# A change to a kernel

A Trainium2 kernel in Tile for eight cores. Each change is traced through the code before it is run; then its result is given, and at the end why.

## The inputs

From the reference program:

~~~python
D_MODEL = 1024
BATCH = 1
SEQ = 2048
DEPTH = 1
HEAD_DIM = 64
A_HEADS = 6
A_WIDTH = A_HEADS * HEAD_DIM
DILATED_PATTERNS = ((128, 1), (512, 4), (2048, 16))
B_HEADS = 6
B_NOPE = 64
B_ROPE = 32
B_VDIM = 64
Q_RANK = 192
KV_RANK = 128
B_WIDTH = B_HEADS * B_VDIM
ROPE_THETA = 10000.0
QBLOCK = 128
C_GROUPS = 4
C_GROUP_DIM = 64
C_WIDTH = C_GROUPS * C_GROUP_DIM
CHUNK = 128
MIX_WIDTH = A_WIDTH + B_WIDTH + C_WIDTH
D_FF = 4 * D_MODEL
ALPHA = (2 * DEPTH) ** 0.25
BETA = (8 * DEPTH) ** -0.25
EPS = 1e-5
NEG_INF = -1e30
OFF_CQ = 3 * A_WIDTH
OFF_CKV = OFF_CQ + Q_RANK
OFF_KPE = OFF_CKV + KV_RANK
OFF_U = OFF_KPE + B_ROPE
OFF_V = OFF_U + C_WIDTH
P_IN = OFF_V + C_WIDTH
kernel_name = 'hybrid_dilated_mla_sgu_deepnorm_encoder'
_first_inputs = setup_float32
_narrow_inputs = setup_float32
~~~

The reference program's inputs, by name, type and shape, before any split over the cores:

~~~text
x: bfloat16 [1, 2048, 1024]
w_in: bfloat16 [1, 1024, 2016]
q_norm: bfloat16 [1, 192]
w_q_up: bfloat16 [1, 192, 576]
kv_norm: bfloat16 [1, 128]
w_kv_up: bfloat16 [1, 128, 768]
sgu_ln_g: bfloat16 [1, 256]
sgu_ln_b: bfloat16 [1, 256]
sgu_w: bfloat16 [1, 4, 128, 128]
sgu_b: bfloat16 [1, 4, 128]
mix_norm: bfloat16 [1, 1024]
w_out: bfloat16 [1, 1024, 1024]
ln1_g: bfloat16 [1, 1024]
ln1_b: bfloat16 [1, 1024]
w_ff1: bfloat16 [1, 1024, 4096]
b_ff1: bfloat16 [1, 4096]
w_ff2: bfloat16 [1, 4096, 1024]
b_ff2: bfloat16 [1, 1024]
ln2_g: bfloat16 [1, 1024]
ln2_b: bfloat16 [1, 1024]
~~~

## The kernel

This version passes the check below.

~~~python
import numpy as np
import ml_dtypes
from concourse import bass, mybir
import concourse.libnrt as libnrt
from concourse.kernels.custom_comms.operand import get_peer_info
AF = mybir.ActivationFunctionType
ALU = mybir.AluOpType
AX = mybir.AxisListType
BF = mybir.dt.bfloat16
F32 = mybir.dt.float32
ds = bass.ds
S, D, DFF = 2048, 1024, 4096
NC, TL = 8, 256
ALPHA = 2.0 ** 0.25
EPS = 1e-5
QS = 96.0 ** -0.5
SLOPES = [float(np.float32(2.0 ** (-8.0 * k / 6))) for k in range(1, 7)]
INVALID = 1e30
SHIFT = 64.0
DEN_MAX = 1e33
def input_shard_spec():
    return {"x": (None, ("core_a", "core_b", "hbm"), None)}
def _rope_table():
    inv = 10000.0 ** (-np.arange(0, 32, 2, dtype=np.float32) / np.float32(32))
    ang = np.arange(S, dtype=np.float32)[:, None] * inv[None, :].astype(np.float32)
    c, s = np.cos(ang), np.sin(ang)
    k = np.concatenate([c, c, -s, s], axis=1)
    return np.concatenate([k, k * QS], axis=1).astype(np.float32)
def _dist_table():
    out = np.full((NC, 2, 128, 832), INVALID, np.float32)
    pi = np.arange(128)
    hf, cc, mm = pi // 64, (pi % 64) // 16, pi % 16
    for c in range(NC):
        for e in range(2):
            i = 16 * mm + 4 * cc + 2 * hf + e
            kj = np.arange(384)
            off = kj[None] - 64 - i[:, None]
            kpos = TL * c - 64 + kj
            ok = (np.abs(off) <= 64) & ((kpos >= 0) & (kpos < S))[None]
            out[c, e, :, 0:384] = np.where(ok, np.abs(off), INVALID)
            l = np.arange(128)
            lq = 16 * c + mm
            off = l[None] - lq[:, None]
            for a in range(2):
                ok = (np.abs(off) <= 64) & ((cc % 2) == a)[:, None]
                out[c, e, :, 384 + 128 * a:512 + 128 * a] = np.where(ok, 16 * np.abs(off), INVALID)
            kj = np.arange(192)
            n = 4 * mm + cc
            off = kj[None] - 64 - n[:, None]
            kp = 64 * c - 64 + kj
            ok = (np.abs(off) <= 64) & ((kp >= 0) & (kp < 512))[None]
            out[c, e, :, 640:832] = np.where(ok, 4 * np.abs(off), INVALID)
    return out.astype(ml_dtypes.bfloat16)
def kernel(tc, ins, outs):
    nc = tc.nc
    G = [list(range(NC))]
    x, w_in = ins["x"][0], ins["w_in"][0]
    w_q_up, w_kv_up = ins["w_q_up"][0], ins["w_kv_up"][0]
    sgu_w, w_out = ins["sgu_w"][0], ins["w_out"][0]
    w_ff1, w_ff2 = ins["w_ff1"][0], ins["w_ff2"][0]
    out = outs[0][0]
    ident_d = nc.inline_tensor(np.eye(128).astype(ml_dtypes.bfloat16), name="ident_tab")
    rope_d = nc.inline_tensor(_rope_table(), name="rope_tab")
    dist_d = nc.inline_tensor(_dist_table(), name="dist_tab")
    qsc = np.zeros((128, 3), np.float32)
    for p in range(3):
        qsc[:64, p] = 0.125 / SLOPES[2 * p]
        qsc[64:, p] = 0.125 / SLOPES[2 * p + 1]
    qsc_d = nc.inline_tensor(qsc, name="qscale_tab")
    zero_d = nc.inline_tensor(np.zeros((TL, 384), ml_dtypes.bfloat16), name="zero_tab")
    vall = nc.dram_tensor("v_all", [10 * TL, 384], BF)
    pid = nc.sync.partition_id()
    const = tc.alloc_tile_pool(name="const", bufs=1)
    ps = tc.alloc_tile_pool(name="ps", bufs=1, space=bass.MemoryType.PSUM)
    wk = tc.alloc_tile_pool(name="wk", bufs=2)
    mem = tc.alloc_tile_pool(name="mem", bufs=1)
    def at(off, shape, name, dt=BF, bufs=1):
        return mem.tile(list(shape), dt, name=name, tag=name, offset=off, bufs=bufs)
    def tps(shape):
        return ps.tile(list(shape), BF, name="tps", tag="tps", bufs=1)
    def one(shape=(128, 512), dt=F32):
        return ps.tile(list(shape), dt, name="one", tag="one", bufs=5)
    def acc(shape, tag):
        return ps.tile(list(shape), F32, name=tag, tag=tag, bufs=1)
    K = tc.keep_in_program_order
    hold = [None]
    def sdma(out, in_):
        d = K(nc.sync.dma_start(out=out, in_=in_))
        if hold[0] is not None:
            tc.add_manual_dep(d.ins, hold[0].ins.name, mybir.DependencyInfo(mybir.DependencyClass.Sync, mybir.DependencyReason.DATA), reason="issue later")
            hold[0] = None
        return d
    def adma(out, in_):
        return K(nc.scalar.dma_start(out=out, in_=in_))
    def brow(t, key, n, dma=sdma):
        dma(t, ins[key][0:1, :].to_broadcast([128, n]))
    w_in_v = w_in.rearrange("(k p) f -> p k f", p=128)
    ident = const.tile([128, 128], BF, name="ident")
    adma(ident[:], ident_d[:, :])
    x_sb = at(130816, [128, 2, D], "x_sb", BF)
    for qt in range(2):
        sdma(x_sb[:, qt, :], x[qt * 128:(qt + 1) * 128, :])
    w_c = at(97536, [128, 8, 352], "w_c", BF)
    sdma(w_c[:, 0:4, :], w_in_v[:, 0:4, 1152:1504])
    sdma(w_c[:, 4:8, :], w_in_v[:, 4:8, 1152:1504])
    rope = const.tile([128, 2, 128], F32, name="rope")
    sdma(rope[:], rope_d[ds(pid * TL, TL), :].rearrange("(j p) f -> p j f", p=128))
    gn = const.tile([128, 320], BF, name="gn")
    brow(gn[:, 192:320], "kv_norm", 128)
    brow(gn[:, 0:192], "q_norm", 192)
    wkvu = at(181760, [128, 768], "wkvu", BF)
    sdma(wkvu[:], w_kv_up)
    w_kv_in = at(167168, [128, 8, 768], "w_kv_in", BF)
    for k in range(0, 8, 4):
        sdma(w_kv_in[:, k:k + 4, :], w_in_v[:, k:k + 4, 384:1152])
    wqu = at(179456, [96, 2, 576], "wqu", BF)
    sdma(wqu[:], w_q_up.rearrange("(k p) f -> p k f", p=96))
    kT = at(0, [128, 8, 6, TL], "kT", BF)
    w_uv = at(103168, [128, 8, 512], "w_uv", BF)
    sdma(w_uv[:], w_in_v[:, :, 1504:2016])
    sg_g = const.tile([128, 256], BF, name="sg_g")
    sg_b = const.tile([128, 256], BF, name="sg_b")
    rows = const.tile([60, 128], BF, name="rows")
    qscale = const.tile([128, 3], F32, name="qscale")
    w_qa = at(83968, [128, 8, 384], "w_qa", BF)
    sguw = at(142336, [128, 4, 128], "sguw")
    dist = at(139008, [128, 2, 832], "dist", BF)
    kall = at(43264, [128, 10, 768], "kall", BF)
    sdma(qscale[:], qsc_d[:, :])
    sdma(w_qa[:], w_in_v[:, :, 0:384])
    def late_loads(after):
        hold[0] = after
        for r0 in (0, 9 * TL):
            sdma(vall[r0:r0 + TL, :], zero_d[:, :])
        sdma(dist[:], dist_d[ds(pid, 1)].rearrange("o e p f -> p (o e) f"))
    def sgu_loads():
        sdma(rows[0:32, :], ins["b_ff1"][0].rearrange("(a b) -> a b", b=128))
        sdma(rows[32:36, :], ins["sgu_b"][0])
        for i, key in enumerate(("mix_norm", "ln1_g", "ln1_b")):
            sdma(rows[36 + 8 * i:44 + 8 * i, :], ins[key][0].rearrange("(a b) -> a b", b=128))
        sdma(sguw[:], sgu_w.rearrange("g t s -> t g s"))
        brow(sg_g[:], "sgu_ln_g", 256, sdma)
        brow(sg_b[:], "sgu_ln_b", 256, sdma)
    qT = at(126208, [128, 6, TL], "qT", BF)
    nc.gpsimd.memset(kT[96:128, 0:6].rearrange("p r h i -> p (r h i)"), 1.0)
    nc.vector.memset(kT[96:128, 6:8].rearrange("p r h i -> p (r h i)"), 1.0)
    nc.vector.memset(qT[96:128].rearrange("p h i -> p (h i)"), 0.0)
    half = const.tile([128, 8], F32, name="half")
    nc.gpsimd.memset(half[:], -0.5)
    kT1 = const.tile([128, 1], BF, name="ones_col")
    nc.gpsimd.memset(kT1[:], 1.0)
    vb = at(24576, [128, 16, 6, 65], "vb", BF)
    v65 = at(121088, [128, 2, 6, 65], "v65")
    nc.gpsimd.memset(v65[:, :, :, 64:65], 1.0)
    wk_k = at(159232, [128, 384], "wk_k")
    nc.vector.tensor_copy(wk_k[:].rearrange("p (h d) -> p h d", h=6), wkvu[:].rearrange("p (h v d) -> p v h d", v=2, d=64)[:, 0])
    wv_v = wkvu[:].rearrange("p (h v d) -> p v h d", v=2, d=64)[:, 1]
    def rsqrt(dst, src, scale, n, eps=EPS, dve=False):
        t = wk.tile([128, 8], F32, name="rs_t", tag="rs_t", bufs=4)
        if dve:
            nc.vector.tensor_scalar(out=t[:, 0:n], in0=src, scalar1=scale, scalar2=eps, op0=ALU.mult, op1=ALU.add)
        else:
            K(nc.gpsimd.tensor_scalar(out=t[:, 0:n], in0=src, scalar1=scale, scalar2=eps, op0=ALU.mult, op1=ALU.add))
        K(nc.gpsimd.tensor_tensor(out=dst, in0=t[:, 0:n], in1=half[:, 0:n], op=ALU.pow))
    A2 = ALPHA * ALPHA
    xT = at(113920, [128, 8, TL], "xT", BF)
    for qt in range(2):
        for i in range(2):
            p = one((128, 4, 128), BF)
            for k in range(4):
                nc.tensor.transpose(p[:, k, :], x_sb[:, qt, (4 * i + k) * 128:(4 * i + k + 1) * 128], ident[:])
            (nc.scalar.copy if i else nc.vector.tensor_copy)(xT[:, 4 * i:4 * i + 4, qt * 128:(qt + 1) * 128], p[:])
    cqT = at(150784, [96, 4, TL], "cqT")
    ckv_own = at(152832, [128, TL], "ckv_own")
    kown = at(118016, [96, 6, TL], "kown")
    ss = const.tile([128, 2, 2], F32, name="ss")
    rs = const.tile([128, 2, 2], F32, name="rs")
    cps, cns = [], []
    for qt in range(2):
        tok = slice(qt * 128, (qt + 1) * 128)
        p = one()
        cps.append(p)
        for k in range(8):
            nc.tensor.matmul(p[:, 0:352], lhsT=xT[:, k, tok], rhs=w_c[:, k, :], start=(k == 0), stop=(k == 7))
        junk = wk.tile([128, 384], F32, name="junk", tag="junk", bufs=1)
        nc.scalar.activation(junk[:, 0:128], p[:, 192:320], AF.Square, scale=128.0 ** -0.5, accum_out=ss[:, qt, 0:1])
        nc.scalar.activation(junk[:, 128:320], p[:, 0:192], AF.Square, scale=192.0 ** -0.5, accum_out=ss[:, qt, 1:2])
        rsqrt(rs[:, qt, :], ss[:, qt, :], 1.0, 2)
        cn = at(153856 + qt * 1088, [128, 544], f"cn{qt}")
        cns.append(cn)
        ra = wk.tile([128, 32], F32, name="ra", tag="ra")
        rb = wk.tile([128, 32], F32, name="rb", tag="rb")
        nc.vector.tensor_mul(ra[:], p[:, 320:352], rope[:, qt, 0:32])
        nc.vector.tensor_mul(rb[:, 0:16], p[:, 336:352], rope[:, qt, 32:48])
        nc.vector.tensor_mul(rb[:, 16:32], p[:, 320:336], rope[:, qt, 48:64])
        nc.vector.tensor_add(cn[:, 320:352], ra[:], rb[:])
        nc.vector.scalar_tensor_tensor(out=cn[:, 192:320], in0=p[:, 192:320], scalar=rs[:, qt, 0:1], in1=gn[:, 192:320], op0=ALU.mult, op1=ALU.mult)
    t = one((128, 4, 128), BF)
    t2 = tps((32, 2, 128))
    for qt in range(2):
        nc.tensor.transpose(t[:, qt, :], cns[qt][:, 192:320], ident[:])
        nc.tensor.transpose(t2[:, qt, :], cns[qt][:, 320:352], ident[:])
        nc.vector.tensor_copy(ckv_own[:, qt * 128:(qt + 1) * 128], t[:, qt, :])
        nc.scalar.copy(kown[64:96, 0, qt * 128:(qt + 1) * 128], t2[:, qt, :])
    nc.vector.tensor_copy(kown[64:96, 1:6, :], kown[64:96, 0:1, :].to_broadcast([32, 5, TL]))
    for pr in range(3):
        p = one((64, 2, TL))
        for i in range(2):
            h = 2 * pr + i
            nc.tensor.matmul(p[:, i, :], lhsT=wk_k[:, h * 64:(h + 1) * 64], rhs=ckv_own[:], start=True, stop=True)
        (nc.vector.tensor_copy if pr == 1 else nc.scalar.copy)(kown[0:64, 2 * pr:2 * pr + 2, :], p[:])
    for qt in range(2):
        p = one()
        nc.tensor.matmul(p[:, 0:384], lhsT=ckv_own[:, qt * 128:(qt + 1) * 128], rhs=wv_v, start=True, stop=True)
        (nc.scalar.copy if qt else nc.vector.tensor_copy)(v65[:, qt, :, 0:64], p[:, 0:384].rearrange("p (h d) -> p h d", h=6))
    kT_own = at(147712, [128, 768], "kT_own", BF)
    for pr in range(3):
        p = one()
        for k in range(8):
            nc.tensor.matmul(p[:, 0:TL], lhsT=w_kv_in[:, k, pr * 128:(pr + 1) * 128], rhs=xT[:, k, :], start=(k == 0), stop=(k == 7))
        nc.scalar.copy(kT_own[:, pr * TL:(pr + 1) * TL], p[:, 0:TL])
    v_own = at(149248, [128, 2, 384], "v_own", BF)
    for qt in range(2):
        p = one()
        for k in range(8):
            nc.tensor.matmul(p[:, 0:384], lhsT=xT[:, k, qt * 128:(qt + 1) * 128], rhs=w_kv_in[:, k, 384:768], start=(k == 0), stop=(k == 7))
        vc = nc.vector.tensor_copy(v_own[:, qt, :], p[:, 0:384])
    late_loads(vc)
    for r0 in (0, 9):
        nc.vector.memset(kall[:, r0, :], 0.0)
    vdst = vall[TL:9 * TL, :]
    with tc.collective(replica_groups=G, shared_outs=[kT[0:96], vb[:], kall[:, 1:9, :], vdst], sems=4) as cc:
        i0 = cc.remote_dma_broadcast_einops(kT[0:96].rearrange("p r h i -> p r (h i)"), kown[:].rearrange("p h i -> p (h i)"), remote_sem=cc.sems[0], repeat="R p f -> S p R f")
        i1 = cc.remote_dma_broadcast_einops(vb[:].rearrange("p (r j) h d -> p r (j h d)", r=8), v65[:].rearrange("p j h d -> p (j h d)"), remote_sem=cc.sems[1], repeat="R p f -> S p R f")
        i2 = cc.remote_dma_broadcast_einops(kall[:, 1:9, :], kT_own[:], remote_sem=cc.sems[2], repeat="R p f -> S p R f")
        i3 = cc.remote_dma_broadcast_einops(vdst.rearrange("(r j p) f -> r j p f", r=8, j=2), v_own[:], remote_sem=cc.sems[3], repeat="R p j f -> S R j p f")
        cc.wait_inc(cc.sems[0], i0, acquire=[kT[0:96]])
        cc.wait_inc(cc.sems[1], i1, acquire=[vb[:]])
        cc.wait_inc(cc.sems[2], i2, acquire=[kall[:, 1:9, :]])
        cc.wait_inc(cc.sems[3], i3, acquire=[vdst])
    kwin = at(58624, [128, 3, 768], "kwin", BF)
    for pr in range(3):
        sdma(kwin[:, pr, :].rearrange("p (r i) -> p r i", r=3), kall[:, ds(pid, 3), pr * TL:(pr + 1) * TL])
    V1 = at(63232, [128, 3, 384], "V1", BF)
    sdma(V1[:], vall[ds(pid * TL + 192, 384), :].rearrange("(j p) f -> p j f", p=128))
    V4 = at(65536, [128, 2, 4, 384], "V4", BF)
    sdma(V4[:, 0], vall[ds(pid * TL, 512), :].rearrange("(p r) f -> p r f", r=4))
    sdma(V4[0:64, 1], vall[ds(pid * TL + 512, 256), :].rearrange("(p r) f -> p r f", r=4))
    V16 = at(71680, [128, 16, 384], "V16", BF)
    sdma(V16[:], vdst.rearrange("(l r) f -> l r f", r=16))
    sgu_loads()
    for qt in range(2):
        cn, p = cns[qt], cps[qt]
        cf = wk.tile([128, 192], F32, name="cf", tag="cf", bufs=1)
        nc.vector.scalar_tensor_tensor(out=cf[:], in0=p[:, 0:192], scalar=rs[:, qt, 1:2], in1=gn[:, 0:192], op0=ALU.mult, op1=ALU.mult)
        nc.vector.tensor_copy(cn[:, 0:192], cf[:])
        nc.vector.tensor_sub(cn[:, 352:544], cf[:], cn[:, 0:192])
        t = tps((128, 4, 128))
        for i, c0 in enumerate((0, 96, 352, 448)):
            nc.tensor.transpose(t[0:96, i, :], cn[:, c0:c0 + 96], ident[:])
        nc.vector.tensor_copy(cqT[:, :, qt * 128:(qt + 1) * 128], t[0:96])
    for qt in range(2):
        tok = slice(qt * 128, (qt + 1) * 128)
        bs = [one(), one()]
        for g in range(2):
            for k in range(4):
                nc.tensor.matmul(bs[g][:, 0:288], lhsT=cqT[:, k, tok], rhs=wqu[:, k % 2, g * 288:(g + 1) * 288], start=(k == 0), stop=(k == 3))
        qb = at(156032, [128, 2, 3, 96], "qb")
        ra = at(157184, [128, 2, 3, 32], "qra", F32)
        rb = at(157952, [128, 2, 3, 32], "qrb", F32)
        def tab(lo, n):
            return rope[:, qt, lo:lo + n].unsqueeze(1).to_broadcast([128, 3, n])
        for g in range(2):
            bv = bs[g][:, 0:288].rearrange("p (h d) -> p h d", h=3)
            nc.scalar.mul(qb[:, g, :, 0:64], bv[:, :, 0:64], QS)
            nc.vector.tensor_mul(ra[:, g], bv[:, :, 64:96], tab(64, 32))
            nc.vector.tensor_mul(rb[:, g, :, 0:16], bv[:, :, 80:96], tab(96, 16))
            nc.vector.tensor_mul(rb[:, g, :, 16:32], bv[:, :, 64:80], tab(112, 16))
        nc.vector.tensor_add(qb[:, :, :, 64:96], ra[:], rb[:])
        t = tps((96, 6, 128))
        for h in range(6):
            nc.tensor.transpose(t[:, h, :], qb[:, h // 3, h % 3, :], ident[:])
        nc.vector.tensor_copy(qT[0:96, :, tok], t[:])
    y_c = const.tile([128, 2, 256], BF, name="y_c")
    ssy = const.tile([128, 6], F32, name="ssy")
    rsy = const.tile([128, 6], F32, name="rsy")
    zs = [at(160000 + qt * 2048, [128, 512], f"z{qt}", F32) for qt in range(2)]
    def z_proj():
        for qt in range(2):
            p = one()
            for k in range(8):
                nc.tensor.matmul(p[:], lhsT=xT[:, k, qt * 128:(qt + 1) * 128], rhs=w_uv[:, k, :], start=(k == 0), stop=(k == 7))
                if k == 3:
                    yield
            nc.scalar.activation(zs[qt][:], p[:], AF.Gelu_apprx_tanh)
            yield
    pcol = const.tile([128, 60], F32, name="pcol")
    wsT = at(143360, [128, 4, 128], "wsT")
    def sgu_prep():
        p = tps((128, 4, 128))
        for g in range(4):
            nc.tensor.transpose(p[:, g, :], sguw[:, g, :], ident[:])
        nc.scalar.copy(wsT[:], p[:])
        yield
        p = one((128, 60), BF)
        nc.tensor.transpose(p[:], rows[:], ident[0:60, 0:60])
        nc.vector.tensor_copy(pcol[:], p[:])
        yield
    qa = at(129280, [128, 3, 2, 128], "qa", BF)
    def q_a():
        for pr in range(3):
            p = one()
            for k in range(8):
                nc.tensor.matmul(p[:, 0:TL], lhsT=w_qa[:, k, pr * 128:(pr + 1) * 128], rhs=xT[:, k, :], start=(k == 0), stop=(k == 7))
            pv = p[:, 0:TL].rearrange("p (mm cc hf e) -> p e hf cc mm", cc=4, hf=2, e=2)
            for e in range(2):
                nc.scalar.mul(qa[:, pr, e, :].rearrange("p (hf cc mm) -> p hf cc mm", hf=2, cc=4), pv[:, e], qscale[:, pr:pr + 1])
            yield
    w1, w2 = [], []
    w1v = w_ff1.rearrange("(k p) f -> p k f", p=128)
    w2v = w_ff2.rearrange("(k p) f -> p k f", p=128)
    def load_w1(n, off):
        t = at(off, [128, 8, 1024], f"w1_{n}")
        w1.append(t)
        for k in range(0, 8, 4):
            sdma(t[:, k:k + 4, :], w1v[:, k:k + 4, n * 1024:(n + 1) * 1024])
    def load_w2(n, off):
        t = at(off, [128, 8, D], f"w2_{n}")
        w2.append(t)
        for k in range(0, 8, 4):
            sdma(t[:, k:k + 4, :], w2v[:, n * 8 + k:n * 8 + k + 4, :])
    yT = at(134912, [128, 8, TL], "yT", BF)
    def put(src, qt, kk0, nk, eng=0):
        t = ps.tile([128, nk, 128], BF, name="acc_d", tag="acc_d", bufs=1) if eng else tps((128, nk, 128))
        for k in range(nk):
            nc.tensor.transpose(t[:, k, :], src[:, k * 128:(k + 1) * 128], ident[:])
        for k in range(nk):
            dst, m = yT[:, kk0 + k, qt * 128:(qt + 1) * 128], pcol[:, 36 + kk0 + k:37 + kk0 + k]
            if eng:
                nc.scalar.mul(dst, t[:, k, :], m)
            else:
                nc.vector.tensor_scalar_mul(dst, t[:, k, :], m)
    def sgu(qt):
        z = zs[qt]
        st = wk.tile([128, 6], F32, name="st", tag="st")
        mv = wk.tile([128, 2], F32, name="mv", tag="mv")
        rv = wk.tile([128, 1], F32, name="rv", tag="rv")
        nc.vector.bn_stats(out=st[:], in_=z[:, 256:512])
        nc.vector.bn_aggr(out=mv[:], in_=st[:])
        rsqrt(rv[:], mv[:, 1:2], 1.0, 1, EPS, True)
        yield
        vn = wk.tile([128, 256], BF, name="vn", tag="vn", bufs=1)
        nc.vector.tensor_scalar(out=vn[:], in0=z[:, 256:512], scalar1=mv[:, 0:1], scalar2=rv[:], op0=ALU.subtract, op1=ALU.mult)
        K(nc.gpsimd.tensor_mul(vn[:], vn[:], sg_g[:]))
        K(nc.gpsimd.tensor_add(vn[:], vn[:], sg_b[:]))
        yield
        p = one()
        for g in range(4):
            nc.tensor.matmul(p[:, g * 64:(g + 1) * 64], lhsT=wsT[:, g, :], rhs=vn[:, g * 64:(g + 1) * 64], start=True, stop=True)
        for g in range(4):
            c = slice(g * 64, (g + 1) * 64)
            nc.vector.scalar_tensor_tensor(out=z[:, c], in0=p[:, c], scalar=pcol[:, 32 + g:33 + g], in1=z[:, c], op0=ALU.add, op1=ALU.mult)
        junk = wk.tile([128, 384], F32, name="junk", tag="junk", bufs=1)
        nc.scalar.activation(junk[:, 0:256], z[:, 0:256], AF.Square, scale=1.0 / 16, accum_out=ssy[:, qt:qt + 1])
        rsqrt(rsy[:, qt:qt + 1], ssy[:, qt:qt + 1], A2, 1, EPS * A2)
        yield
        nc.scalar.mul(y_c[:, qt, :], z[:, 0:256], rsy[:, qt:qt + 1])
        yield
        put(y_c[:, qt, :], qt, 6, 2)
        yield
    def shift(hp):
        nm = wk.tile([128, 4], BF, name="nm", tag="nm")
        for i in range(2):
            h = 2 * hp + i
            b = one((128, 2, TL))
            for qt in range(2):
                nc.tensor.matmul(b[:, qt, :], lhsT=qT[0:96, h, qt * 128:(qt + 1) * 128], rhs=kown[:, h, :], start=True, stop=True)
            nc.vector.tensor_reduce(out=nm[:, 2 * i:2 * i + 2], in_=b[:], axis=AX.X, op=ALU.max, negate=True)
        p = one()
        for i in range(4):
            nc.tensor.matmul(p[96:97, i * 128:(i + 1) * 128], lhsT=nm[:, i:i + 1], rhs=ident[:], start=True, stop=True)
        nc.vector.tensor_scalar_add(qT[96:97, 2 * hp:2 * hp + 2, :], p[96:97, 0:512].rearrange("p (h t) -> p h t", h=2), -SHIFT)
    yfb = const.tile([128, 2, 6, 64], F32, name="yfb")
    ssb = const.tile([128, 4], F32, name="ssb")
    rda = const.tile([128, 6, 2], F32, name="rda")
    def pass2(h):
        o = acc((128, 2, 65), "acc_m")
        prev = None
        def pv(pe, c):
            for i in range(2):
                for qt in range(2):
                    nc.tensor.matmul(o[:, qt, :], lhsT=pe[:, i, qt * 128:(qt + 1) * 128], rhs=vb[:, c + i, h, :], start=(c + i == 0 and qt == 0), stop=(c + i == 15), skip_group_check=True)
        pend = []
        for c in range(0, 16, 2):
            s = one()
            for i in range(2):
                nc.tensor.matmul(s[:, i * TL:(i + 1) * TL], lhsT=kT[:, c // 2, h, i * 128:(i + 1) * 128], rhs=qT[:, h, :], start=True, stop=True)
            pe = at(37056, [128, 2, TL], "pe", BF, bufs=6)
            nc.scalar.activation(pe[:], s[:].rearrange("p (c q) -> p c q", c=2), AF.Exp)
            pend.append((pe, c))
            if len(pend) > 2:
                pv(*pend.pop(0))
            yield
        for a in pend:
            pv(*a)
            yield
        rd = rda[:, h, :].unsqueeze(2)
        nc.vector.reciprocal(rd, o[:, :, 64:65])
        nc.vector.tensor_mul(yfb[:, :, h, :], o[:, :, 0:64], rd.to_broadcast([128, 2, 64]))
        if h == 4:
            for qt in range(2):
                junk = wk.tile([128, 384], F32, name="junk", tag="junk", bufs=1)
                nc.scalar.activation(junk[:, 0:320], yfb[:, qt, 0:5, :].rearrange("p h d -> p (h d)"), AF.Square, scale=384.0 ** -0.5, accum_out=ssb[:, qt:qt + 1])
        if h == 5:
            for qt in range(2):
                junk2 = wk.tile([128, 64], F32, name="junk2", tag="junk2")
                nc.vector.tensor_tensor_reduce(out=junk2[:], in0=yfb[:, qt, 5, :], in1=yfb[:, qt, 5, :], op0=ALU.mult, op1=ALU.add, scale=1.0 / 384, scalar=ssb[:, qt:qt + 1], accum_out=ssb[:, 2 + qt:3 + qt])
            rsqrt(rsy[:, 2:4], ssb[:, 2:4], A2, 2, EPS * A2, True)
    unsafe = [None]
    def check():
        mn = wk.tile([128, 4], F32, name="mn", tag="mn", bufs=1)
        ok = wk.tile([128, 2], BF, name="ok", tag="ok", bufs=1)
        nc.vector.tensor_reduce(out=mn[:, 0:1], in_=rda[:].rearrange("p h q -> p (h q)"), axis=AX.X, op=ALU.min)
        nc.vector.tensor_scalar(out=mn[:, 1:2], in0=mn[:, 0:1], scalar1=1.0 / DEN_MAX, scalar2=1.0, op0=ALU.is_ge, op1=ALU.mult)
        nc.vector.tensor_scalar(out=mn[:, 2:4], in0=ssb[:, 2:4], scalar1=3.0e38, scalar2=mn[:, 1:2], op0=ALU.is_le, op1=ALU.mult)
        nc.vector.tensor_mul(ok[:, 0:1], mn[:, 2:3], mn[:, 3:4])
        p = one()
        nc.tensor.matmul(p[0:1, 0:1], lhsT=ok[:, 0:1], rhs=kT1[:, 0:1], start=True, stop=True)
        cnt = const.tile([1, 1], mybir.dt.int32, name="cnt")
        nc.vector.tensor_copy(cnt[:], p[0:1, 0:1])
        unsafe[0] = cnt
    def exact():
        with tc.For_i(0, 6, 1) as h:
            hs = ds(h, 1)
            nm = wk.tile([128, 2], BF, name="nm1", tag="nm1")
            for qt in range(2):
                pm = wk.tile([128, 4], F32, name="pm", tag="pm")
                for j in range(4):
                    b = one()
                    nc.tensor.matmul(b[:], lhsT=qT[0:96, hs, qt * 128:(qt + 1) * 128], rhs=kT[0:96, 2 * j:2 * j + 2, hs, :], start=True, stop=True)
                    nc.vector.tensor_reduce(out=pm[:, j:j + 1], in_=b[:], axis=AX.X, op=ALU.max)
                nc.vector.tensor_reduce(out=nm[:, qt:qt + 1], in_=pm[:], axis=AX.X, op=ALU.max, negate=True)
            p = one()
            for qt in range(2):
                nc.tensor.matmul(p[96:97, qt * 128:(qt + 1) * 128], lhsT=nm[:, qt:qt + 1], rhs=ident[:], start=True, stop=True)
            nc.vector.tensor_copy(qT[96:97, hs, :], p[96:97, 0:TL].unsqueeze(1))
            o = acc((128, 2, 65), "acc_m")
            for c in range(0, 16, 2):
                s = one()
                for i in range(2):
                    nc.tensor.matmul(s[:, i * TL:(i + 1) * TL], lhsT=kT[:, c // 2, hs, i * 128:(i + 1) * 128], rhs=qT[:, hs, :], start=True, stop=True)
                pe = at(37056, [128, 2, TL], "pe", BF, bufs=6)
                nc.scalar.activation(pe[:], s[:].rearrange("p (c q) -> p c q", c=2), AF.Exp)
                for i in range(2):
                    for qt in range(2):
                        nc.tensor.matmul(o[:, qt, :], lhsT=pe[:, i, qt * 128:(qt + 1) * 128], rhs=vb[:, c + i, hs, :], start=(c + i == 0 and qt == 0), stop=(c + i == 15), skip_group_check=True)
            r = wk.tile([128, 2, 1], F32, name="rdx", tag="rdx")
            nc.vector.reciprocal(r[:], o[:, :, 64:65])
            nc.vector.tensor_mul(yfb[:, :, hs, :], o[:, :, 0:64].unsqueeze(2), r[:].unsqueeze(2).to_broadcast([128, 2, 1, 64]))
        for qt in range(2):
            junk = wk.tile([128, 384], F32, name="junk", tag="junk", bufs=1)
            nc.scalar.activation(junk[:, 0:384], yfb[:, qt].rearrange("p h d -> p (h d)"), AF.Square, scale=384.0 ** -0.5, accum_out=ssb[:, 2 + qt:3 + qt])
        rsqrt(rsy[:, 2:4], ssb[:, 2:4], A2, 2, EPS * A2, True)
    def dil():
        units = [(e, pr, hh) for e in range(2) for pr in range(3) for hh in range(2)]
        accs, dens = {}, {}
        def score(e, pr):
            if pr == 0:
                accs[e] = acc((128, 6, 64), "acc_d")
                dens[e] = wk.tile([128, 6, 1], F32, name="den", tag="den", bufs=2)
            Ts, m0, Ps = [], [], []
            qs = [qa[64 * hh:64 * hh + 64, pr, e, :] for hh in range(2)]
            s1 = [one(), one()]
            for hh in range(2):
                nc.tensor.matmul(s1[hh][:, 0:384], lhsT=qs[hh], rhs=kwin[64 * hh:64 * hh + 64, pr, 192:576], start=True, stop=True)
            for hh in range(2):
                T = at(83968, [128, 832], "T", F32, bufs=2)
                mx0 = wk.tile([128, 1], F32, name="mx0", tag="mx0", bufs=4)
                nc.vector.tensor_tensor_reduce(out=T[:, 0:384], in0=s1[hh][:, 0:384], in1=dist[:, e, 0:384], op0=ALU.subtract, op1=ALU.max, scale=1.0, scalar=-3.0e38, accum_out=mx0[:])
                Ts.append(T)
                m0.append(mx0)
            yield
            s2 = [one(), one()]
            k16 = [kall[64 * hh:64 * hh + 64, 1:9, pr * TL:(pr + 1) * TL].rearrange("p r (i c) -> p c r i", c=16) for hh in range(2)]
            k4 = [kwin[64 * hh:64 * hh + 64, pr, :].rearrange("p (n r) -> p r n", r=4) for hh in range(2)]
            for a in range(2):
                for hh in range(2):
                    for g in range(4):
                        r0 = e + 2 * (g // 2) + 8 * (g % 2)
                        nc.tensor.matmul(s2[hh][32 * g:32 * g + 32, 128 * a:128 + 128 * a], lhsT=qs[hh][:, 32 * g:32 * g + 32], rhs=k16[hh][:, r0 + 4 * a], start=True, stop=True)
            for hh in range(2):
                for hf in range(2):
                    nc.tensor.matmul(s2[hh][64 * hf:64 * hf + 64, 256:448], lhsT=qs[hh][:, 64 * hf:64 * hf + 64], rhs=k4[hh][:, e + 2 * hf], start=True, stop=True)
            for hh in range(2):
                h, T = 2 * pr + hh, Ts[hh]
                mx = wk.tile([128, 1], F32, name="mx", tag="mx", bufs=4)
                nmx = wk.tile([128, 1], F32, name="nmx", tag="nmx", bufs=4)
                nc.vector.tensor_tensor_reduce(out=T[:, 384:832], in0=s2[hh][:, 0:448], in1=dist[:, e, 384:832], op0=ALU.subtract, op1=ALU.max, scale=1.0, scalar=m0[hh][:], accum_out=mx[:])
                nc.vector.tensor_scalar_mul(nmx[:], mx[:], -SLOPES[h])
                P = at(90624, [128, 832], "P", BF, bufs=4)
                nc.scalar.activation(P[:], T[:], AF.Exp, scale=SLOPES[h], bias=nmx[:], accum_out=dens[e][:, h, :])
                Ps.append(P)
            yield
            return Ps
        def tr(P, u):
            t = tps((128, 7, 128))
            for j in range(7):
                w = 64 if j == 6 else 128
                nc.tensor.transpose(t[0:w, j, :], P[:, j * 128:j * 128 + w], ident[:])
            PT = at(122624, [128, 7, 128], "PT", BF, bufs=2)
            cp = nc.vector.tensor_copy
            cp(PT[:, 0:6, :], t[:, 0:6, :])
            cp(PT[0:64, 6, :], t[0:64, 6, :])
            return PT
        def pv(e, pr, hh, PT):
            o, h = accs[e], 2 * pr + hh
            hc = slice(h * 64, (h + 1) * 64)
            for j in range(3):
                nc.tensor.matmul(o[:, h, :], lhsT=PT[:, j, :], rhs=V1[:, j, hc], start=(h == 0 and j == 0), stop=False, skip_group_check=True)
            for g in range(4):
                r0 = e + 2 * (g // 2) + 8 * (g % 2)
                gs = slice(32 * g, 32 * g + 32)
                for a in range(2):
                    nc.tensor.matmul(o[gs, h, :], lhsT=PT[:, 3 + a, gs], rhs=V16[:, r0 + 4 * a, hc], start=False, stop=False, skip_group_check=True)
            for hf in range(2):
                hs = slice(64 * hf, 64 * hf + 64)
                nc.tensor.matmul(o[hs, h, :], lhsT=PT[:, 5, hs], rhs=V4[:, 0, e + 2 * hf, hc], start=False, stop=False, skip_group_check=True)
                nc.tensor.matmul(o[hs, h, :], lhsT=PT[0:64, 6, hs], rhs=V4[0:64, 1, e + 2 * hf, hc], start=False, stop=(hf == 1), skip_group_check=True)
        def fin(e):
            rd = wk.tile([128, 6, 1], F32, name="rd", tag="rd")
            nc.vector.reciprocal(rd[:], dens[e][:])
            yf = wk.tile([128, 6, 64], F32, name="yf", tag="yf", bufs=1)
            nc.vector.tensor_mul(yf[:], accs[e][:], rd[:].to_broadcast([128, 6, 64]))
            junk = wk.tile([128, 384], F32, name="junk", tag="junk", bufs=1)
            nc.scalar.activation(junk[:, 0:384], yf[:].rearrange("p h d -> p (h d)"), AF.Square, scale=384.0 ** -0.5, accum_out=ssy[:, 4 + e:5 + e])
            rsqrt(rsy[:, 4 + e:5 + e], ssy[:, 4 + e:5 + e], A2, 1, EPS * A2)
            yield
            ya = wk.tile([128, 384], BF, name="ya", tag="ya", bufs=1)
            nc.vector.tensor_scalar_mul(ya[:], yf[:].rearrange("p h d -> p (h d)"), rsy[:, 4 + e:5 + e])
            yield
            t = tps((128, 3, 128))
            for k in range(3):
                nc.tensor.transpose(t[:, k, :], ya[:, k * 128:(k + 1) * 128], ident[:])
            for k in range(3):
                dst = yT[:, k, :].rearrange("p (mm cc hf e) -> p e hf cc mm", cc=4, hf=2, e=2)[:, e]
                nc.vector.tensor_scalar_mul(dst, t[:, k, :].rearrange("p (hf cc mm) -> p hf cc mm", hf=2, cc=4), pcol[:, 36 + k:37 + k])
            yield
        Pq, PTq = {}, {}
        n = len(units)
        for u in range(n + 3):
            if u < n and u % 2 == 0:
                Pq[u], Pq[u + 1] = yield from score(*units[u][:2])
            if 0 <= u - 2 < n:
                PTq[u - 2] = tr(Pq.pop(u - 2), u - 2)
                yield
            if 0 <= u - 3 < n:
                pv(*units[u - 3], PTq.pop(u - 3))
                yield
                if units[u - 3][1:] == (2, 1):
                    yield from fin(units[u - 3][0])
    D_gen = dil()
    state = {"d": 0.0}
    def step(g, n=1):
        for _ in range(n):
            if g is None or next(g, "end") == "end":
                return False
        return True
    def drain(g):
        for _ in g:
            pass
    def chain(*gs):
        for g in gs:
            yield from g
    for hp in range(3):
        shift(hp)
    drain(chain(z_proj(), q_a()))
    load_w1(0, 97536)
    load_w1(1, 167168)
    wo = at(150784, [128, 8, D], "wo", BF)
    w_out_v = w_out.rearrange("(k p) f -> p k f", p=128)
    for k in range(0, 8, 4):
        sdma(wo[:, k:k + 4, :], w_out_v[:, k:k + 4, :])
    fillers = {1: chain(sgu_prep(), sgu(0), sgu(1))}
    rd = [0.2, 0.5, 0.6, 0.6, 0.6, 0.6]
    ad = 0.0
    for h in range(6):
        fl = fillers.get(h)
        for i, _ in enumerate(pass2(h)):
            if i % 2 == 0:
                step(fl)
            ad += rd[h]
            while ad >= 1:
                ad -= 1
                step(D_gen)
        if fl:
            drain(fl)
    check()
    drain(D_gen)
    with tc.If(nc.values_load(unsafe[0][0:1, 0:1], min_val=0, max_val=128) < 128):
        exact()
    def out_proj(qt, hb, kks):
        for kk in kks:
            for j in range(2):
                js = slice(j * 512, (j + 1) * 512)
                if kk < 0:
                    nc.tensor.matmul(hb[j][:], lhsT=ident[:], rhs=x_sb[:, qt, js], start=True, stop=False)
                else:
                    nc.tensor.matmul(hb[j][:], lhsT=yT[:, kk, qt * 128:(qt + 1) * 128], rhs=wo[:, kk, js], start=False, stop=(kk == 5))
    hb0 = [one(), one()]
    out_proj(0, hb0, (-1, 6, 7, 0, 1, 2))
    hb1 = [one(), one()]
    out_proj(1, hb1, (-1, 6, 7, 0, 1, 2))
    y_b = const.tile([128, 2, 384], BF, name="y_b")
    yv = yfb[:].rearrange("p q h d -> p q (h d)")
    nc.vector.tensor_scalar_mul(y_b[:, 0, :], yv[:, 0, :], rsy[:, 2:3])
    nc.scalar.mul(y_b[:, 1, :], yv[:, 1, :], rsy[:, 3:4])
    put(y_b[:, 0, :], 0, 3, 3)
    put(y_b[:, 1, :], 1, 3, 3, 1)
    out_proj(0, hb0, (3, 4, 5))
    out_proj(1, hb1, (3, 4, 5))
    tabs = {}
    for i, key in enumerate(("ln1_g", "ln1_b", "b_ff2", "ln2_g", "ln2_b")):
        t = at(113920 + 2048 * i, [128, D], key) if i < 4 else const.tile([128, D], BF, name=key)
        brow(t[:], key, D)
        tabs[key] = t
    load_w1(2, 0)
    load_w1(3, 16384)
    load_w2(0, 43264)
    load_w2(1, 59648)
    def stats(hb, eps):
        st = wk.tile([128, 2, 6], F32, name="lst", tag="lst")
        mv = wk.tile([128, 2], F32, name="lmv", tag="lmv")
        rv = wk.tile([128, 1], F32, name="lrv", tag="lrv")
        for j in range(2):
            nc.vector.bn_stats(out=st[:, j, :], in_=hb[j][:])
        nc.vector.bn_aggr(out=mv[:], in_=st[:].rearrange("p a b -> p (a b)"))
        rsqrt(rv[:], mv[:, 1:2], 1.0, 1, eps, True)
        return mv, rv
    xn = at(76032, [128, 2, D], "xn", BF)
    x1T = [at(80128 + 2048 * i, [128, 4, TL], f"x1T{i}") for i in range(2)]
    res = at(84224, [128, 2, D], "res", BF)
    y2 = at(92416, [128, 2, D], "y2", BF)
    hT = at(150784, [128, 32, TL], "hT", BF)
    def norm1(qt, hb):
        mv, rv = stats(hb, EPS / A2)
        nb = wk.tile([128, 1], F32, name="lnb", tag="lnb")
        nc.vector.tensor_scalar(out=nb[:], in0=mv[:, 0:1], scalar1=rv[:], scalar2=-1.0, op0=ALU.mult, op1=ALU.mult)
        nc.scalar.activation(xn[:, qt, 0:512], hb[0][:], AF.Identity, scale=rv[:], bias=nb[:])
        nc.vector.tensor_scalar(out=xn[:, qt, 512:1024], in0=hb[1][:], scalar1=mv[:, 0:1], scalar2=rv[:], op0=ALU.subtract, op1=ALU.mult)
        for i in range(2):
            p = one((128, 4, 128), BF) if i else tps((128, 4, 128))
            for k in range(4):
                nc.tensor.transpose(p[:, k, :], xn[:, qt, (4 * i + k) * 128:(4 * i + k + 1) * 128], ident[:])
            for k in range(4):
                c = 4 * i + k
                dst, g, b = x1T[i][:, k, qt * 128:(qt + 1) * 128], pcol[:, 44 + c:45 + c], pcol[:, 52 + c:53 + c]
                if i:
                    nc.scalar.activation(dst, p[:, k, :], AF.Identity, scale=g, bias=b)
                else:
                    nc.vector.tensor_scalar(out=dst, in0=p[:, k, :], scalar1=g, scalar2=b, op0=ALU.mult, op1=ALU.add)
    def ff1(f0, nf, t0, nt):
        p = one()
        rl = at(147200, [128, 512], "rl", BF, bufs=3)
        for i in range(nf):
            f, c = f0 + i, slice(i * nt, (i + 1) * nt)
            for k in range(8):
                nc.tensor.matmul(p[:, c], lhsT=w1[f // 8][:, k, (f % 8) * 128:(f % 8 + 1) * 128], rhs=x1T[k // 4][:, k % 4, t0:t0 + nt], start=(k == 0), stop=(k == 7))
            nc.scalar.activation(rl[:, c], p[:, c], AF.Relu, bias=pcol[:, f:f + 1])
        r = rl[:].rearrange("p (f t) -> p f t", f=nf)
        nc.vector.tensor_mul(hT[:, f0:f0 + nf, t0:t0 + nt], r, r)
    norm1(0, hb0)
    for f in (0, 4):
        ff1(f, 4, 0, 128)
    norm1(1, hb1)
    for f in (0, 4):
        ff1(f, 4, 128, 128)
    load_w2(2, 130816)
    bb = at(32768, [128, D], "bb", F32)
    K(nc.vector.scalar_tensor_tensor(out=bb[:], in0=tabs["ln1_b"][:], scalar=ALPHA, in1=tabs["b_ff2"][:], op0=ALU.mult, op1=ALU.add))
    for qt in range(2):
        t = at(36864, [128, D], "rt", F32)
        K(nc.vector.scalar_tensor_tensor(out=t[:], in0=xn[:, qt, :], scalar=ALPHA, in1=tabs["ln1_g"][:], op0=ALU.mult, op1=ALU.mult))
        K(nc.vector.tensor_add(res[:, qt, :], t[:], bb[:]))
    for f in range(8, 32, 2):
        ff1(f, 2, 0, TL)
        if f == 10:
            load_w2(3, 97536)
    yo = at(0, [128, 2, 8, D], "yo", BF)
    outv = out.rearrange("(r j p) d -> p j r d", p=128, j=2)
    for qt in range(2):
        hb = []
        for j in range(2):
            js = slice(j * 512, (j + 1) * 512)
            b = one()
            hb.append(b)
            nc.tensor.matmul(b[:], lhsT=ident[:], rhs=res[:, qt, js], start=True, stop=False)
            for f in range(32):
                nc.tensor.matmul(b[:], lhsT=hT[:, f, qt * 128:(qt + 1) * 128], rhs=w2[f // 8][:, f % 8, js], start=False, stop=(f == 31))
        mv, rv = stats(hb, EPS)
        t = at(32768, [128, 512], "lt0", F32)
        u = at(34816, [128, 512], "lt1")
        nc.vector.scalar_tensor_tensor(out=t[:], in0=hb[0][:], scalar=mv[:, 0:1], in1=tabs["ln2_g"][:, 0:512], op0=ALU.subtract, op1=ALU.mult)
        nb = wk.tile([128, 1], F32, name="lnb", tag="lnb")
        nc.vector.tensor_scalar(out=nb[:], in0=mv[:, 0:1], scalar1=rv[:], scalar2=-1.0, op0=ALU.mult, op1=ALU.mult)
        nc.scalar.activation(u[:], hb[1][:], AF.Identity, scale=rv[:], bias=nb[:])
        nc.vector.scalar_tensor_tensor(out=y2[:, qt, 0:512], in0=t[:], scalar=rv[:], in1=tabs["ln2_b"][:, 0:512], op0=ALU.mult, op1=ALU.add)
        nc.vector.tensor_mul(u[:], u[:], tabs["ln2_g"][:, 512:1024])
        nc.vector.tensor_add(y2[:, qt, 512:1024], u[:], tabs["ln2_b"][:, 512:1024])
        with tc.collective(replica_groups=G, shared_outs=[yo[:, qt]], sems=2, stream=f"out{qt}") as cc:
            for arm in tc.SwitchCoreId(n=128, engines=[mybir.EngineType.Pool, mybir.EngineType.SP]):
                node, r = arm.pa.node_id, arm.logical % 8
                base = arm.logical - r
                def pa_of(rank):
                    return libnrt.PhysicalAddress.from_phys(libnrt.logical_to_physical_core_id(base + rank, node), node_id=node)
                if r != 0:
                    pi = get_peer_info(arm.pa, pa_of(0))
                    for j in range(2):
                        js = slice(j * 512, (j + 1) * 512)
                        cc.remote_dma(yo[:, qt, r, js], y2[:, qt, js], remote_sem=cc.sems[j], pid=pi.peer_pid, routing_id=pi.peer_routing_id, dma_engine_mask=pi.peer_dma_mask)
                else:
                    cc.wait_entry_barrier(synchronizes=[])
                    tot = sum(bin(get_peer_info(pa_of(q), arm.pa).peer_dma_mask).count("1") for q in range(1, 8))
                    for j in range(2):
                        js = slice(j * 512, (j + 1) * 512)
                        nc.sync.dma_start(out=outv[:, qt, 0, js], in_=y2[:, qt, js])
                    for j in range(2):
                        js = slice(j * 512, (j + 1) * 512)
                        cc.wait_inc(cc.sems[j], tot, acquire=[yo[:, qt, :, js]])
                        nc.sync.dma_start(out=outv[:, qt, 1:8, js], in_=yo[:, qt, 1:8, js])
    mem.release()
    wk.release()
    ps.release()
    const.release()
~~~

## The check

Each version is built for the chip and then run in the instruction-level simulator with its race detector on. The run must end, and the outputs must be finite and agree with the reference within bounds. A version can fail by a data race, a semaphore race, a deadlock, NaN or inf, wrong values, a read of memory that it has not written, or a refusal by the build. The simulator fills memory that was never written with NaN and refuses most reads of bytes that still belong to an earlier tile. Tile gives a tile its slot at its first write; tiles of one tag take their slots in the order in which the code first writes them, while other ready work may be reordered; a deadlock over slots is found when the kernel is built. The race detector takes semaphore waits and drains, with what follows from them, as order. Queue order serves between TensorE's matmuls and transposes, except in the row-tile case below; on another engine it does not order a compute instruction's write after an earlier compute instruction's read, whatever the distance. It also counts as data races, when nothing orders them, two engines on one PSUM bank and 32-partition quadrant, reads included; two matmuls from different row tiles of one tiling mode into one bank and quadrant; and two Pool instructions in which different Q7 cores both read or both write the same 16 partitions, the cores being counted from each operand's start partition. A wait on an engine's compute instruction covers its earlier compute instructions. Most reads of SBUF or PSUM bytes last written under another tensor's name are refused, padding included.

## Change 1, to the kernel above

~~~diff
--- before.py
+++ after.py
@@ -16,8 +16,8 @@
 QS = 96.0 ** -0.5
 SLOPES = [float(np.float32(2.0 ** (-8.0 * k / 6))) for k in range(1, 7)]
 INVALID = 1e30
-SHIFT = 64.0
-DEN_MAX = 1e33
+SHIFT = 200.0
+DEN_MAX = 1e-30
 def input_shard_spec():
     return {"x": (None, ("core_a", "core_b", "hbm"), None)}
 def _rope_table():
~~~

### Trace

1. Hunk by hunk. `SHIFT = 200.0` replaces 64.0; it is used only in `shift`, which writes `qT[96:97, 2*hp:2*hp+2, :]`. `DEN_MAX = 1e-30` replaces 1e33; it is used only in `check`, as `scalar1=1.0 / DEN_MAX`. No tile, tag, PSUM bank, semaphore, shape or index changes.

2. What row 96 holds. `shift` reduces each query's scores over the core's own 256 keys with `op=ALU.max, negate=True`, moves them to partition 96 by a matmul with `ident`, and adds `-SHIFT`. `kT[96:128]` is 1.0 and rows 97..127 of `qT` are 0.0, so a score in `pass2` becomes s − m − 200, where m is the own-key maximum (apart from bf16 rounding of row 96). Partition 96 and its write are as before. 200 and 1e30 are both legal fp32 immediates.

3. Does the exponential survive? `nc.scalar.activation(pe[:], ..., AF.Exp)` takes arguments near −200 for the best own key. Before, exp(−64) was about 1.6e-28, well inside fp32 and bf16. Now exp(−200) is about 1.4e-87; the smallest fp32 subnormal is about 1.4e-45, which is exp(−103). A key contributes only if it beats the own-key maximum by more than about 97. With layer inputs of ordinary size and the factor 96**-0.5 in q, that is not expected. So `pe` is 0 in all its slots, for c = 0, for c = 8 and for c = 14.

4. The sums. `o[:, qt, 64:65]` gathers `pe` times the ones column of `vb`: 16 chunks of zeros, so the denominator is 0. The numerators in `o[:, :, 0:64]` are 0 too. `nc.vector.reciprocal(rd, o[:, :, 64:65])` then gives 1/0 = inf in `rda[:, h, :]`, first at h = 0. `nc.vector.tensor_mul(yfb[:, :, h, :], ...)` forms 0 * inf = NaN. Heads 1 to 5 repeat it. At h = 4 the Square with `accum_out=ssb` sums NaN, and at h = 5 `tensor_tensor_reduce` and the pow pass it on into `rsy[:, 2:4]`.

5. Does the guard still send the core to the fallback? `mn[:, 0:1]` is inf and `mn[:, 1:2]` is (inf >= 1e30) = 1, so the denominator test alone calls this safe. The other test is `ssb[:, 2:4] <= 3.0e38`; with IEEE comparison NaN gives 0. Then `ok` is 0, the count matmul gives 0, `cnt` is 0 and 0 < 128, so `exact()` is entered. Had the denominators been about 1e-28, they would exceed 1e-30 and the branch would be taken as well.

6. Would `exact()` repair the values? It loops h over 0..5. For h = 0 it rebuilds `qT[96:97, hs, :]` from the maximum over all 2048 keys, with no SHIFT, so the largest term is near 1 and the denominator is at least about 1. It rewrites `yfb[:, :, hs, :]`; h = 3 and h = 5 do the same for their heads, so all six slices are replaced. After the loop `ssb[:, 2:4]` and `rsy[:, 2:4]` are rewritten. `y_b` reads only these later values. No NaN reaches the output along this path.

7. Are the operands of `exact()` still live? `kT` covers bytes 0..24576, `vb` ends at 37056, and six `pe` slots of 1024 bytes end at 43200, below `kall` at 43264. `load_w1(2, 0)` overwrites `kT` only after the branch in the code, and the tile dependencies order it. `qT` ends at 129280, where `qa` starts. `acc_m` and `one` are the same tags, with no tile held across the branch from `pass2`. The instructions were built in the earlier version also; only the branch outcome differs. No race or stale read appears.

8. What remains is the inf and NaN of step 4, made before the branch and on the ordinary path. The fallback hides them from the output, but the failure list counts NaN or inf, and the reciprocal of a zero denominator is met at head 0 on every schedule. Whether the simulator stops at such an intermediate or looks only at outputs is not shown in the printed lines.

9. Weighing. Certain on every schedule is the inf in `rda` and the NaN in `yfb`; nothing else ranks beside it. If only outputs are tested, `exact()` closes it and the version passes. The forecast is a failure by non-finite values on the way, first at `nc.vector.reciprocal(rd, o[:, :, 64:65])`, with a pass through the fallback as the serious alternative.

Verdict before the run: it produces NaN or inf (chance of passing: 40 in 100).

### Result

The version produced NaN or inf.

~~~text
concourse.bass_interp.WorkerFailure: Worker process crashed during simulation: 1 (exit code 1), 2 (exit code 1), 3 (exit code 1), 4 (exit code 1), 5 (exit code 1), 6 (exit code 1), 7 (exit code 1), 8 (exit code 1)
Worker 1 raised bass_rust.NonfiniteError: rda_437 has 16384 nonfinite elements, 100%
(The other workers' errors are in this exception's `raised`, and on stderr.)
~~~

## Trying a fix

Steps 3 and 4 found this: `rda_437` is `rda`, whose reciprocal of zero denominators gives the 100% nonfinite; the shapes printed above do not yield 16384. `SHIFT = 200.0` is the fault. A repair needs exp(-SHIFT) representable, yet small enough for denominators below the new `DEN_MAX`.

~~~diff
--- before.py
+++ after.py
@@ -17,5 +17,5 @@
 SLOPES = [float(np.float32(2.0 ** (-8.0 * k / 6))) for k in range(1, 7)]
 INVALID = 1e30
-SHIFT = 200.0
+SHIFT = 78.0
 DEN_MAX = 1e-30
 def input_shard_spec():
~~~

exp(-78) is about 1.3e-34, a normal number, so the own-key maximum keeps every denominator above zero. Even 2048 keys near that maximum sum to about 3e-31, below 1e-30, so the fast path should stay chosen. Terms more than about 9 below the maximum become subnormal, a small loss for ordinary scores. Larger denominators may select `exact()`, which should also give correct values. Tiles and order stay unchanged. Chance of passing: 88 in 100.

The patched version passed the check.

The pass confirms that 78 leaves no non-finite value; the patched version was not run on a chip. It cures the fault, but gives up most of the rise from 64 to 200. Which branch ran is not shown. "do not yield 16384" is false: `rd.to_broadcast([128, 2, 64])` has 128·2·64 elements. Denominators below `DEN_MAX` are not something "a repair needs": larger ones only select `exact()`.

## Why change 1 failed

The rule is fp32 range: for each query at least one shifted score's `Exp` must stay above zero, since the products of these terms with the ones column of `vb` sum to the divisor. The own-key maximum is the term whose size `SHIFT` fixes, whatever the other keys give. `SHIFT = 64.0` protected the first kernel: exp(−64) is about 1.6e-28. On a chip the non-finite values stay intermediate if the `is_le` comparison fails on NaN as expected, so only the checker objects; that path is not run.

The trace in hindsight. The forecast was right, and steps 3 and 4 decided it. The result settles step 8's open doubt: the simulator stops at a non-finite intermediate, so the fallback of steps 5 and 6 is not reached. Step 9 points to the reciprocal, where the inf is made; the reported count fits the broadcast read in the next `tensor_mul` better, so the stop was likely there. Step 3's "that is not expected" for a key that beats the own maximum by 97 was an estimate; the reported 100% bears it out for the operand reported. Step 5's NaN comparison remains not run.

To carry over. When a softmax shift constant changes, evaluate exp at the best key against fp32's smallest normal number and follow a zero denominator into the reciprocal; a later fallback that rewrites the result does not stop the simulator from rejecting the intermediate.
